# A change to a kernel

A Trainium2 kernel in Tile for eight cores. Each change is traced through the code before it is run; then its result is given, and at the end why.

## The inputs

From the reference program:

~~~python
D_MODEL = 1024
BATCH = 1
SEQ = 2048
DEPTH = 1
CHUNK = 64
HEAD_DIM = 64
N_HEADS_A = 8
N_HEADS_B = 8
D_A = N_HEADS_A * HEAD_DIM
D_B = N_HEADS_B * HEAD_DIM
D_MIX = D_A + D_B
N_LEFT_CHUNKS = 8
BAND_CHUNKS = N_LEFT_CHUNKS + 1
REL_CLIP = 128
Q_BLOCK = 128
D_FF = 2816
CONV_WIDTH = 3
LN_EPS = 1e-5
DEEPNORM_ALPHA = (2.0 * DEPTH) ** 0.25
DEEPNORM_BETA = (8.0 * DEPTH) ** -0.25
PROJ_COLS = 3 * D_A + N_HEADS_A + 3 * D_B
SPLITS = (D_A, 2 * D_A, 3 * D_A, 3 * D_A + N_HEADS_A,
          3 * D_A + N_HEADS_A + D_B, 3 * D_A + N_HEADS_A + 2 * D_B)
kernel_name = "hymba_style_fox_chunkband_convffn_deepnorm"
_drawn_inputs = setup_float32
def setup_float32(seed: int = 0) -> dict:
    key = jax.random.key(0)
    ks = jax.random.split(key, 16)
    f32 = jnp.float32
    x = jax.random.normal(ks[0], (BATCH, SEQ, D_MODEL), f32)
    col_scale = np.ones((PROJ_COLS,), np.float32)
    col_scale[2 * D_A:3 * D_A] = DEEPNORM_BETA
    col_scale[SPLITS[5]:] = DEEPNORM_BETA
    w_in = jax.random.normal(ks[1], (DEPTH, D_MODEL, PROJ_COLS), f32) * (D_MODEL ** -0.5) * jnp.asarray(col_scale)
    b_forget = jax.random.uniform(ks[2], (DEPTH, N_HEADS_A), f32, 2.0, 5.0)
    rel_bias = jax.random.normal(ks[3], (DEPTH, N_HEADS_B, 2 * REL_CLIP + 1), f32) * 0.5
    w_out = jax.random.normal(ks[4], (DEPTH, D_MIX, D_MODEL), f32) * (D_MIX ** -0.5) * DEEPNORM_BETA
    ln1_g = 1.0 + 0.05 * jax.random.normal(ks[5], (DEPTH, D_MODEL), f32)
    ln1_b = 0.02 * jax.random.normal(ks[6], (DEPTH, D_MODEL), f32)
    w_up = jax.random.normal(ks[7], (DEPTH, D_MODEL, 2 * D_FF), f32) * (D_MODEL ** -0.5)
    conv_w = jax.random.normal(ks[8], (DEPTH, CONV_WIDTH, 2 * D_FF), f32) * (CONV_WIDTH ** -0.5)
    conv_b = 0.02 * jax.random.normal(ks[9], (DEPTH, 2 * D_FF), f32)
    w_down = jax.random.normal(ks[10], (DEPTH, D_FF, D_MODEL), f32) * (D_FF ** -0.5) * DEEPNORM_BETA
    ln2_g = 1.0 + 0.05 * jax.random.normal(ks[11], (DEPTH, D_MODEL), f32)
    ln2_b = 0.02 * jax.random.normal(ks[12], (DEPTH, D_MODEL), f32)
    return {"x": x, "w_in": w_in, "b_forget": b_forget, "rel_bias": rel_bias, "w_out": w_out,
            "ln1_g": ln1_g, "ln1_b": ln1_b, "w_up": w_up, "conv_w": conv_w, "conv_b": conv_b,
            "w_down": w_down, "ln2_g": ln2_g, "ln2_b": ln2_b}
def setup_float32(seed=0):
    import zlib
    import numpy as np
    out = dict(_drawn_inputs(seed))
    spreads = {}
    factors = {'rel_bias': 7.119, 'conv_b': 6.395, 'ln2_b': 2.892}
    for name, (base, spread) in spreads.items():
        noise = np.random.default_rng([zlib.crc32(name.encode()), seed]).standard_normal(out[name].shape)
        drawn = base * np.exp(spread * noise) if base else spread * noise
        out[name] = __import__('jax').numpy.asarray(drawn.astype(out[name].dtype))
    for name, factor in factors.items():
        out[name] = (out[name] * factor).astype(out[name].dtype)
    return out
def setup_inputs():
    return {k: jnp.asarray(v).astype(jnp.bfloat16) for k, v in setup_float32(0).items()}
~~~

## The kernel

This version passes the check below.

~~~python
import math
import numpy as np
import concourse.bass as bass
import concourse.tile as tile
from concourse import act_sets, mybir
from concourse.kernels.custom_comms.mesh import tile_mesh_allgather_device
from concourse.replica_groups import get_cc_xor_peer_info
F32 = mybir.dt.float32
BF = mybir.dt.bfloat16
I32 = mybir.dt.int32
AF = mybir.ActivationFunctionType
OP = mybir.AluOpType
ALPHA = 2.0 ** 0.25
EPS = 1e-5
GROUPS = [list(range(8))]
N_PAIR = 22
EARLY = 12
EXP_LN_SET = [s.name for s in act_sets.SETS].index("natural_log_exp_and_others")
AXES = ("core_a", "core_b", "hbm")
def input_shard_spec():
    return {
        "rel_bias": (None, AXES, None),
        "b_forget": (None, AXES),
    }
def kernel(tc, ins, outs):
    nc = tc.nc
    x = ins["x"][0]
    w_in = ins["w_in"][0]
    w_out = ins["w_out"][0]
    w_up = ins["w_up"][0]
    w_down = ins["w_down"][0]
    out = outs[0][0]
    pid = nc.partition_id()
    KB = 1024
    pools = []
    def pool(**kw):
        p = tc.tile_pool(**kw)
        pools.append(p)
        return p.__enter__()
    man = pool(name="man", bufs=1)
    cst = pool(name="cst", bufs=1)
    wk = pool(name="wk", bufs=2)
    sf = pool(name="sf", bufs=1)
    ps = pool(name="ps", bufs=1, space=bass.MemoryType.PSUM)
    xT = man.tile([128, 8, 2064], BF, name="xT", offset=0)
    wd_a = man.tile([128, 16, 1024], BF, name="wd_a", offset=0)
    wd_b = man.tile([128, 6, 1024], BF, name="wd_b", offset=33 * KB)
    base = 45 * KB
    QA = man.tile([128, 2048], BF, name="QA", offset=base)
    KA = man.tile([128, 2048], BF, name="KA", offset=base + 4 * KB)
    QB = man.tile([128, 2048], BF, name="QB", offset=base + 8 * KB)
    KBt = man.tile([128, 2048], BF, name="KBt", offset=base + 12 * KB)
    V = man.tile([128, 16, 130], BF, name="V", offset=base + 16 * KB)
    QAs, KAs, QBs, KBs = ([t[:, i * 512:(i + 1) * 512] for i in range(4)] for t in (QA, KA, QB, KBt))
    Vs = [V[:, 4 * i:4 * i + 4, :] for i in range(4)]
    base_p = base + 20 * KB + 256
    n_p = 4
    PAs = [man.tile([128, 16, 128], BF, name=f"PA{i}", offset=base_p + i * 5376) for i in range(n_p)]
    PBs = [man.tile([128, 5, 128], BF, name=f"PB{i}", offset=base_p + i * 5376 + 4096) for i in range(n_p)]
    def tl(t4, i):
        return t4[i // 4][:, (i % 4) * 128:(i % 4) * 128 + 128]
    n_late = N_PAIR - EARLY
    late_bytes = n_late * 4 * KB
    end_p = max(base_p + n_p * 5376, base + late_bytes)
    wu_late = [
        man.tile([128, 8, 2, 128], BF, name=f"wul{i}", offset=base + i * 4 * KB) for i in range(n_late)
    ]
    off = (end_p + 31) // 32 * 32
    wo = man.tile([128, 8, 1024], BF, name="wo", offset=off)
    every = man.tile([128, 8, 1024], BF, name="every", offset=off)
    off += 16 * KB
    wu_early = man.tile([128, 8, 2, EARLY * 128], BF, name="wue", offset=off)
    off += EARLY * 4 * KB
    wq = man.tile([128, 8, 128], BF, name="wq", offset=off)
    wk_ = man.tile([128, 8, 128], BF, name="wk_", offset=off + 2 * KB)
    wv = man.tile([128, 8, 129], BF, name="wv", offset=off + 4 * KB)
    rT = man.tile([128, 8, 130], F32, name="rT", offset=off)
    r2s = [man.tile([128, 1024], F32, name=f"r2f{b}", offset=off) for b in range(2)]
    off += 6176
    ident = cst.tile([128, 128], BF, name="ident")
    nc.gpsimd.memset(ident[:], 0.0)
    nc.gpsimd.affine_select(ident[:], ident[:], pattern=[[-1, 128]], compare_op=OP.not_equal, fill=1.0,
                            base=0, channel_multiplier=1)
    tri = cst.tile([128, 128], F32, name="tri")
    nc.gpsimd.memset(tri[:], 1.0)
    nc.gpsimd.affine_select(tri[:], tri[:], pattern=[[1, 128]], compare_op=OP.is_ge, fill=0.0,
                            base=0, channel_multiplier=-1)
    onesf = cst.tile([128, 128], F32, name="onesf")
    nc.gpsimd.memset(onesf[:], 1.0)
    ones_m = cst.tile([128, 128], BF, name="ones_m")
    nc.gpsimd.memset(ones_m[:], 1.0 / 1024.0)
    mhalf = cst.tile([128, 1], F32, name="mhalf")
    nc.gpsimd.memset(mhalf[:], -0.5)
    eps_t = cst.tile([128, 1], F32, name="eps_t")
    nc.gpsimd.memset(eps_t[:], EPS / (ALPHA * ALPHA))
    bias_n = sf.tile([128, 2176], BF, name="bias_n")
    nc.vector.memset(bias_n[:, 0:512], 0.0)
    nc.scalar.add_instruction(mybir.InstLoadActFuncSet(
        name=nc.get_next_instruction_name(), act_func_set_id=EXP_LN_SET, engine=mybir.EngineType.Activation))
    def wslice(c0, n, reg_mult):
        return w_in[:, bass.ds(pid * reg_mult + c0, n)].rearrange("(k p) c -> p k c", p=128)
    nc.scalar.dma_start(wq[:, :, 0:64], wslice(0, 64, 64))
    nc.scalar.dma_start(wk_[:, :, 0:64], wslice(512, 64, 64))
    nc.scalar.dma_start(wq[:, :, 64:128], wslice(1544, 64, 64))
    nc.scalar.dma_start(wk_[:, :, 64:128], wslice(2056, 64, 64))
    nc.scalar.dma_start(wv[:, :, 128:129], wslice(1536, 1, 1))
    nc.scalar.dma_start(wv[:, :, 0:64], wslice(1024, 64, 64))
    nc.scalar.dma_start(wv[:, :, 64:128], wslice(2568, 64, 64))
    nc.vector.memset(xT[:, :, 0:16], 0.0)
    for h in range(2):
        for kk in range(8):
            nc.sync.dma_start(xT[:, kk, 16 + h * 1024:16 + (h + 1) * 1024],
                              x[h * 1024:(h + 1) * 1024, kk * 128:(kk + 1) * 128], transpose=True)
    bfg = cst.tile([128, 1], BF, name="bfg")
    nc.gpsimd.dma_start(bfg[:], ins["b_forget"][0:1, 0:1].broadcast_to([128, 1]))
    rb_skew = nc.dram_tensor("rb_skew", [128, 400], BF)
    nc.gpsimd.dma_start(rb_skew[:, 0:257], ins["rel_bias"][0].broadcast_to([128, 257]))
    nc.gpsimd.dma_start(rb_skew[:, 257:384], ins["rel_bias"][0, 0:1, 0:127].broadcast_to([128, 127]))
    c_far = cst.tile([128, 1], BF, name="c_far")
    nc.gpsimd.dma_start(c_far[:], ins["rel_bias"][0, 0:1, 256:257].broadcast_to([128, 1]))
    bt_raw = cst.tile([128, 256], BF, name="bt_raw")
    nc.gpsimd.dma_start(bt_raw[:], bass.AP(rb_skew[:, :].tensor, 128, [[399, 128], [1, 256]]))
    BT = cst.tile([128, 256], F32, name="BT")
    nc.gpsimd.tensor_scalar(BT[:], bt_raw[:], c_far[:], None, OP.subtract)
    nc.gpsimd.affine_select(BT[:], BT[:], pattern=[[-1, 256]], compare_op=OP.is_ge, fill=0.0,
                            base=128, channel_multiplier=1)
    nc.gpsimd.memset(BT[64:128, 0:64], -30000.0)
    cwr = cst.tile([44, 4, 128], BF, name="cwr")
    nc.sync.dma_start(cwr[:, 0:3, :], ins["conv_w"][0].rearrange("j (t c) -> t j c", c=128))
    nc.sync.dma_start(cwr[:, 3, :], ins["conv_b"][0].rearrange("(t c) -> t c", c=128))
    lnr = cst.tile([8, 2, 128], BF, name="lnr")
    nc.sync.dma_start(lnr[:, 0, :], ins["ln1_g"][0].rearrange("(t c) -> t c", c=128))
    nc.sync.dma_start(lnr[:, 1, :], ins["ln1_b"][0].rearrange("(t c) -> t c", c=128))
    msk_np = np.ones((8, 128), np.float32)
    msk_np[0] = 0.0
    msk_t = nc.inline_tensor(msk_np, name="halo_mask")
    hmask = cst.tile([128, 1], F32, name="hmask")
    nc.sync.dma_start(hmask[:], msk_t[bass.ds(pid, 1), :].rearrange("a p -> p a"))
    g2 = cst.tile([128, 1024], BF, name="g2")
    b2 = cst.tile([128, 1024], BF, name="b2")
    big = []
    def load(dst, src):
        i = nc.sync.dma_start(dst, src)
        if len(big) >= 2:
            tc.add_manual_dep(i.ins, big[-2].ins.name,
                              mybir.DependencyInfo(mybir.DependencyClass.Sync, mybir.DependencyReason.DATA),
                              reason="pace")
        big.append(i)
    def load_up(f):
        for vg in range(2):
            c0 = vg * 2816 + f * 128
            src = w_up[:, c0:c0 + (256 if f < EARLY else 128)].rearrange("(k p) c -> p k c", p=128)
            if f < EARLY:
                load(wu_early[:, :, vg, f * 128:f * 128 + (256 if f < EARLY else 128)], src)
            else:
                load(wu_late[f - EARLY][:, :, vg, :], src)
    def load_down(f):
        t = wd_a[:, f:f + 2, :] if f < 16 else wd_b[:, f - 16:f - 14, :]
        load(t, w_down[f * 128:(f + 2) * 128, :].rearrange("(k p) c -> p k c", p=128))
    def load_first():
        for c in range(2):
            for hh in range(2):
                load(wo[hh * 64:(hh + 1) * 64, :, c * 512:(c + 1) * 512],
                     w_out[hh * 512:(hh + 1) * 512, c * 512:(c + 1) * 512].rearrange("(r p) c -> p r c", p=64))
        for f in range(0, 8, 2):
            load_up(f)
    def load_second():
        load(g2[:], ins["ln2_g"][0:1, :].broadcast_to([128, 1024]))
        load(b2[:], ins["ln2_b"][0:1, :].broadcast_to([128, 1024]))
        for f in range(0, 8, 2):
            load_down(f)
        for f in range(8, EARLY, 2):
            load_up(f)
            load_down(f)
        for f in range(12, N_PAIR, 2):
            load_down(f)
    cw = cst.tile([128, 4, 44], F32, name="cw")
    ln1 = cst.tile([128, 2, 8], F32, name="ln1")
    def param_transposes():
        cw_ps = ps.tile([128, 4, 64], BF, tag="o", bufs=2, name="cw_ps")
        for j in range(4):
            nc.tensor.transpose(cw_ps[:, j, 0:44], cwr[:, j, :], ident[0:44, 0:44])
        ln_ps = ps.tile([128, 2, 64], BF, tag="o", bufs=2, name="ln_ps")
        for j in range(2):
            nc.tensor.transpose(ln_ps[:, j, 0:8], lnr[:, j, :], ident[0:8, 0:8])
        nc.vector.tensor_scalar(cw[:, :, 0:22], cw_ps[:, :, 0:22], 1.0 / ALPHA, None, OP.mult)
        nc.vector.tensor_copy(cw[:, :, 22:44], cw_ps[:, :, 22:44])
        nc.vector.tensor_copy(ln1[:], ln_ps[:, :, 0:8])
    for i in range(4):
        nc.gpsimd.memset(Vs[i][:, :, 64:65], 1.0)
        nc.gpsimd.memset(Vs[i][:, :, 129:130], 1.0)
        nc.gpsimd.memset(QBs[i][0:64, :], 0.0)
    Fz = cst.tile([128, 16], F32, name="Fz")
    lf = cst.tile([128, 16], F32, name="lf")
    incl = cst.tile([128, 16], F32, name="incl")
    excl = cst.tile([128, 16], F32, name="excl")
    bff = cst.tile([128, 1], F32, name="bff")
    nc.vector.tensor_copy(bff[:], bfg[:])
    fq = cst.tile([128, 2, 70, 16], BF, name="fq")
    nc.vector.memset(fq[:, 0, :, :], 0.0)
    nc.vector.memset(fq[:, 0, 67:70, :], 1.0)
    nc.vector.memset(fq[:, 1, :, :], 0.0)
    nc.vector.memset(fq[:, 1, 64:67, :], -1.0)
    nident = cst.tile([128, 128], BF, name="nident")
    nc.vector.tensor_scalar(nident[:], ident[:], -1.0, None, OP.mult)
    ones16 = cst.tile([128, 16], F32, name="ones16")
    nc.vector.memset(ones16[:], 1.0)
    def qk_mm(i, kk, dq, dk):
        t0 = 16 + i * 512
        nc.tensor.matmul(dq[:], wq[:, kk, :], xT[:, kk, t0:t0 + 512], start=kk == 0, stop=kk == 7)
        nc.tensor.matmul(dk[:], wk_[:, kk, :], xT[:, kk, t0:t0 + 512], start=kk == 0, stop=kk == 7)
    def v_mm(t, kk, dst, first):
        t0 = 16 + t * 128
        nc.tensor.matmul(dst, xT[:, kk, t0:t0 + 128], wv[:, kk, 0:128], start=(kk == 0 and first), stop=kk == 7,
                         skip_group_check=True)
    def qk_out(i, dq, dk):
        nc.scalar.activation(QAs[i][0:64, :], dq[0:64, :], AF.Copy, scale=0.125)
        nc.vector.tensor_copy(KBs[i][:], dk[:])
        nc.scalar.activation(QBs[i][64:128, :], dq[64:128, :], AF.Copy, scale=0.125)
        nc.scalar.copy(KAs[i][0:64, :], dk[0:64, :])
    def v_out(t0, n, src):
        i, u = divmod(t0, 4)
        nc.vector.tensor_copy(Vs[i][:, u:u + n, :].rearrange("p t (a c) -> p t a c", a=2)[:, :, :, 0:64],
                              src.rearrange("p t (a c) -> p t a c", a=2))
    def f_mm(t, kk, dst):
        t0 = 16 + t * 128
        nc.tensor.matmul(dst[:, t % 8:t % 8 + 1], xT[:, kk, t0:t0 + 128], wv[:, kk, 128:129],
                         start=kk == 0 and t % 8 == 0, stop=kk == 7, skip_group_check=True)
    def proj_first():
        s_q = [ps.tile([128, 512], F32, tag="s", bufs=4, name=f"pq{c}") for c in range(2)]
        s_k = [ps.tile([128, 512], F32, tag="s", bufs=4, name=f"pk{c}") for c in range(2)]
        v_d = [ps.tile([128, 512], F32, tag="d", bufs=2, name=f"pv{c}") for c in range(2)]
        f0 = ps.tile([128, 8], F32, tag="o", bufs=2, name="f0")
        lag = 4
        for kk in range(8):
            for c in range(2):
                qk_mm(c, kk, s_q[c], s_k[c])
            if kk >= lag:
                for t in range(8):
                    f_mm(t, kk - lag, f0)
            if kk >= 6:
                for t in range(4):
                    v_mm(t, kk - 6, v_d[0][:, t * 128:(t + 1) * 128], t == 0)
        for kk in range(8 - lag, 8):
            for t in range(8):
                f_mm(t, kk, f0)
        nc.vector.tensor_scalar(Fz[:, 0:8], f0[:], bff[:], None, OP.add)
        for kk in range(2, 8):
            for t in range(4):
                v_mm(t, kk, v_d[0][:, t * 128:(t + 1) * 128], t == 0)
        for kk in range(4):
            for t in range(4):
                v_mm(4 + t, kk, v_d[1][:, t * 128:(t + 1) * 128], t == 0)
        cum_chain(0, 8)
        qk_out(0, s_q[0], s_k[0])
        v_out(0, 4, v_d[0][:].rearrange("p (t c) -> p t c", c=128))
        for kk in range(4, 8):
            for t in range(4):
                v_mm(4 + t, kk, v_d[1][:, t * 128:(t + 1) * 128], t == 0)
        qk_out(1, s_q[1], s_k[1])
        v_out(4, 4, v_d[1][:].rearrange("p (t c) -> p t c", c=128))
    def proj_quarter(i):
        dq = ps.tile([128, 512], F32, tag="d", bufs=2, name=f"pq{i}")
        dk = ps.tile([128, 512], F32, tag="d", bufs=2, name=f"pk{i}")
        for kk in range(8):
            qk_mm(i, kk, dq, dk)
        qk_out(i, dq, dk)
        for t0, n in ((0, 3), (3, 1)):
            v = ps.tile([128, 512], F32, tag="d", bufs=2, name=f"pv{i}{t0}")
            for t in range(n):
                x0 = 16 + (4 * i + t0 + t) * 128
                for kk in range(8):
                    nc.tensor.matmul(v[:, t * 129:(t + 1) * 129], xT[:, kk, x0:x0 + 128], wv[:, kk, :],
                                     start=kk == 0, stop=kk == 7)
            src = v[:, 0:n * 129].rearrange("p (t c) -> p t c", c=129)
            v_out(4 * i + t0, n, src[:, :, 0:128])
            c = 4 * i + t0
            nc.vector.tensor_scalar(Fz[:, c:c + n], src[:, :, 128], bff[:], None, OP.add)
    def cum_chain(c0, n):
        c = slice(c0, c0 + n)
        ab = wk.tile([128, n], F32, name=f"ab{n}", bufs=1)
        nc.scalar.activation(ab[:], Fz[:, c], AF.Abs)
        ex = wk.tile([128, n], F32, name=f"ex{n}", bufs=1)
        nc.scalar.activation(ex[:], ab[:], AF.Exp, scale=-1.0)
        lg = wk.tile([128, n], F32, name=f"lg{n}", bufs=1)
        nc.scalar.activation(lg[:], ex[:], AF.Ln, bias=1.0)
        nc.vector.scalar_tensor_tensor(lf[:, c], Fz[:, c], 0.0, lg[:], OP.min, OP.subtract)
        nc.vector.tensor_tensor_scan(incl[:, c], ones16[:, c], lf[:, c], incl[:, c0 - 1:c0] if c0 else 0.0, OP.mult, OP.add)
        nc.vector.tensor_tensor(excl[:, c], incl[:, c], lf[:, c], OP.subtract)
        c_ps = ps.tile([128, n], F32, tag="o", bufs=2, name="c_ps")
        nc.tensor.matmul(c_ps[:], tri[:], lf[:, c], start=True, stop=False)
        nc.tensor.matmul(c_ps[:], onesf[:], excl[:, c], start=False, stop=True)
        nc.vector.tensor_copy(fq[:, 0, 64, c], c_ps[:])
        r1 = wk.tile([128, n], F32, name=f"r1{n}", bufs=1)
        nc.vector.tensor_tensor(r1[:], c_ps[:], fq[:, 0, 64, c], OP.subtract)
        nc.vector.tensor_copy(fq[:, 0, 65, c], r1[:])
        nc.vector.tensor_tensor(fq[:, 0, 66, c], r1[:], fq[:, 0, 65, c], OP.subtract)
        nc.vector.tensor_copy(fq[:, 1, 67:70, c], fq[:, 0, 64:67, c])
    def augment(i):
        for a, dst, idn in ((0, QAs[i], ident), (1, KAs[i], nident)):
            aug = ps.tile([128, 512], F32, tag="o", bufs=2, name=f"aug{i}{a}")
            for t in range(4):
                nc.tensor.matmul(aug[0:70, t * 128:(t + 1) * 128], fq[:, a, :, i * 4 + t], idn[:],
                                 start=True, stop=True)
            if a == 0:
                nc.vector.tensor_copy(dst[64:70, :], aug[64:70, :])
            else:
                nc.scalar.copy(dst[64:70, :], aug[64:70, :])
    xres = cst.tile([128, 8, 2, 130], BF, name="xres")
    def take_residual(b):
        nc.gpsimd.tensor_copy(xres[:, :, b, :], xT[:, :, bass.ds(pid * 128 + (b * 1024 + 14), 130)])
    ys = [cst.tile([128, 8, 130], BF, name=f"ys{b}") for b in range(2)]
    yr = [cst.tile([128, 8, 130], BF, name=f"yr{b}") for b in range(2)]
    nc.vector.memset(ys[0][:, 0, 0:2], 0.0)
    recs = [cst.tile([128, 8, 2], F32, name=f"recs{b}") for b in range(2)]
    def attention(qt):
        qa = tl(QAs, qt)
        qb = tl(QBs, qt)
        PA = PAs[qt % n_p]
        PB = PBs[qt % n_p]
        for g in range(0, qt + 1, 4):
            n = min(4, qt + 1 - g)
            s = ps.tile([128, 512], F32, tag="s", bufs=4, name="sA")
            for i in range(n):
                kt = g + i
                nc.tensor.matmul(s[:, i * 128:(i + 1) * 128], tl(KAs, kt)[0:70, :], qa[0:70, :],
                                 start=True, stop=True)
            nc.scalar.activation(PA[:, g:g + n, :].rearrange("p a b -> p (a b)"), s[:, 0:n * 128], AF.Exp)
        nc.gpsimd.affine_select(PA[:, qt, :], PA[:, qt, :], pattern=[[1, 128]], compare_op=OP.is_ge, fill=0.0,
                                base=0, channel_multiplier=-1)
        kts = [qt - i for i in range(5) if qt - i >= 0]
        s = ps.tile([128, 512], F32, tag="s", bufs=4, name="sB")
        near = kts[:2]
        for i, kt in enumerate(near):
            nc.tensor.matmul(s[:, i * 128:(i + 1) * 128], tl(KBs, kt), qb,
                             start=True, stop=True)
        nn = len(near) * 128
        nc.vector.tensor_tensor(s[:, 0:nn], s[:, 0:nn], BT[:, 0:nn], OP.add)
        nc.scalar.activation(PB[:, 0:len(near), :].rearrange("p a b -> p (a b)"), s[:, 0:nn], AF.Exp)
        far = kts[2:]
        if far:
            s2 = ps.tile([128, 512], F32, tag="s", bufs=4, name="sB2")
            for i, kt in enumerate(far):
                nc.tensor.matmul(s2[:, i * 128:(i + 1) * 128], tl(KBs, kt), qb,
                                 start=True, stop=True)
            nc.scalar.activation(PB[:, 2:2 + len(far), :].rearrange("p a b -> p (a b)"), s2[:, 0:len(far) * 128], AF.Exp)
        if len(kts) == 5:
            nc.gpsimd.memset(PB[0:64, 4, 64:128], 0.0)
        o = ps.tile([128, 2, 128], F32, tag="d" if qt >= 12 else "o", bufs=2, name="o")
        for kt in range(qt + 1):
            nc.tensor.matmul(o[:, 0, 0:65], PA[:, kt, :], Vs[kt // 4][:, kt % 4, 0:65], start=kt == 0, stop=kt == qt)
        for i, kt in enumerate(kts):
            nc.tensor.matmul(o[:, 1, 0:65], PB[:, i, :], Vs[kt // 4][:, kt % 4, 65:130], start=i == 0, stop=i == len(kts) - 1)
        b, S = divmod(qt, 8)
        rec = recs[b][:, S, :].unsqueeze(2)
        nc.vector.reciprocal(rec, o[:, :, 64:65])
        y = wk.tile([128, 2, 64], BF, name="y")
        nc.vector.scalar_tensor_tensor(y[:], o[:, :, 0:64], 1.0 / ALPHA, rec.broadcast_to([128, 2, 64]),
                                       OP.mult, OP.mult)
        yt = ps.tile([128, 128], BF, tag="o", bufs=2, name="yt")
        nc.tensor.transpose(yt[:], y[:].rearrange("p a b -> p (a b)"), ident[:])
        nc.vector.tensor_copy(ys[b][:, S, 2:130], yt[:])
        if qt < 15:
            b1, S1 = divmod(qt + 1, 8)
            nc.vector.tensor_copy(ys[b1][:, S1, 0:2], yt[:, 126:128])
    R_LO, R_HI, NEG = 1e-20, 1e20, -1e30
    ENGS = [mybir.EngineType.PE, mybir.EngineType.Activation, mybir.EngineType.DVE, mybir.EngineType.Pool, mybir.EngineType.SP]
    bads = {}
    def count_unsafe(b):
        r = recs[b][:].rearrange("p a b -> p (a b)")
        lo = wk.tile([128, 16], F32, name="lo", bufs=1)
        nc.vector.tensor_scalar(lo[:], r, R_LO, None, OP.is_ge)
        cnt = wk.tile([128, 1], F32, name="cnt", bufs=1)
        nc.vector.scalar_tensor_tensor(lo[:], r, R_HI, lo[:], OP.is_le, OP.mult, accum_out=cnt[:])
        tot = ps.tile([1, 1], F32, tag="o", bufs=2, name="tot")
        nc.tensor.matmul(tot[:], cnt[:], onesf[:, 0:1], start=True, stop=True)
        bads[b] = cst.tile([1, 1], I32, name=f"bad{b}")
        nc.vector.tensor_scalar(bads[b][:], tot[:], -1.0, 2048.0, OP.mult, OP.add)
    def f32_halves(t):
        v = t[:].rearrange("p a b -> p (a b)").bitcast(F32)
        return v[:, 0:512], v[:, 512:1024]
    qa_c = sf.tile([128, 128], BF, name="qa_c")
    qb_c = sf.tile([128, 128], BF, name="qb_c")
    mx = sf.tile([128, 4], F32, name="mx")
    nm = sf.tile([128, 1], F32, name="nm")
    pos = sf.tile([128, 3, 16], F32, name="pos")
    lim = sf.tile([128, 3], F32, name="lim")
    rec_s = sf.tile([128, 2, 1], F32, name="rec_s")
    y_s = sf.tile([128, 2, 64], BF, name="y_s")
    def safe_batch(b):
        s_sb, msk = f32_halves(PAs[2])
        col, rest = f32_halves(PAs[3])
        near, identf = rest[:, 0:256], rest[:, 256:384]
        Pn = PAs[1]
        PT = PAs[0]
        if b == 1:
            nc.gpsimd.tensor_copy(cw[:, 3, :], cw[:, 3, :])
        nc.gpsimd.iota(col, pattern=[[1, 512]], base=0, channel_multiplier=0,
                       allow_small_or_imprecise_dtypes=True)
        for j, (cm, base_, extra) in enumerate(((1, 1, 0.0), (0, 64, 64.0), (0, -512, 64.0))):
            nc.gpsimd.iota(pos[:, j, :], pattern=[[128, 16]], base=base_, channel_multiplier=cm,
                           allow_small_or_imprecise_dtypes=True)
            if extra:
                nc.vector.tensor_scalar(pos[64:128, j, :], pos[64:128, j, :], extra, None, OP.add)
        nc.vector.tensor_copy(identf, ident[:])
        nats = []
        for i in range(2):
            t = ps.tile([128, 128], F32, tag="o", bufs=2, name="nat")
            nc.tensor.matmul(t[:], BT[:, i * 128:(i + 1) * 128], identf, start=True, stop=True)
            nats.append(t)
        for i in range(2):
            nc.vector.tensor_copy(near[:, (1 - i) * 128:(2 - i) * 128], nats[i][:])
        with tc.For_i(0, 8, 1) as iv:
            qt = iv + 8 * b
            nc.vector.tensor_copy(qa_c[0:70, :], QA[0:70, bass.ds(qt * 128, 128)])
            nc.vector.tensor_copy(qb_c[:], QB[:, bass.ds(qt * 128, 128)])
            nc.vector.memset(bias_n[:], 0.0)
            nc.vector.tensor_copy(bias_n[:, bass.ds(qt * 128, 256)], near)
            om = ps.tile([128, 512], F32, tag="o", bufs=2, name="o_s")
            o = om[:, 0:256].rearrange("p (a c) -> p a c", a=2)
            tp = om[:, 256:512].bitcast(BF).rearrange("p (a c) -> p a c", a=4)
            for a in range(2):
                def logits(g):
                    ks = slice(g * 512, (g + 1) * 512)
                    s_ = ps.tile([128, 512], F32, tag="o", bufs=2, name="s_n")
                    if a == 0:
                        nc.tensor.matmul(s_[:], qa_c[0:70, :], KA[0:70, ks], start=True, stop=True)
                    else:
                        nc.tensor.matmul(s_[:], qb_c[:], KBt[:, ks], start=True, stop=True)
                    nc.vector.tensor_scalar(lim[:], pos[:, :, bass.ds(qt, 1)].rearrange("p a b -> p (a b)"),
                                            -512.0 * g, None, OP.add)
                    nc.vector.tensor_scalar(msk, col, lim[:, a:a + 1], NEG, OP.is_ge, OP.mult)
                    nc.vector.tensor_tensor(s_sb, s_[:], msk, OP.add)
                    if a == 1:
                        nc.vector.tensor_scalar(msk, col, lim[:, 2:3], NEG, OP.is_lt, OP.mult)
                        nc.vector.tensor_tensor(s_sb, s_sb, msk, OP.add)
                        nc.vector.tensor_tensor(s_sb, s_sb, bias_n[:, 128 + g * 512:640 + g * 512], OP.add)
                for g in range(2 * b + 2):
                    logits(g)
                    nc.vector.tensor_reduce(mx[:, g:g + 1], s_sb, mybir.AxisListType.X, OP.max)
                nc.vector.tensor_reduce(nm[:], mx[:, 0:2 * b + 2], mybir.AxisListType.X, OP.max)
                nc.vector.tensor_scalar(nm[:], nm[:], -1.0, None, OP.mult)
                for g in range(2 * b + 2):
                    logits(g)
                    nc.scalar.activation(Pn[:, 4 * g:4 * g + 4, :].rearrange("p a b -> p (a b)"), s_sb, AF.Exp,
                                         bias=nm[:])
                    for j in range(4):
                        nc.tensor.transpose(tp[:, j, :], Pn[:, 4 * g + j, :], ident[:])
                    nc.vector.tensor_copy(PT[:, 4 * g:4 * g + 4, :], tp)
                for kt in range(8 * b + 8):
                    nc.tensor.matmul(o[:, a, 0:65], PT[:, kt, :], V[:, kt, a * 65:a * 65 + 65],
                                     start=kt == 0, stop=kt == 8 * b + 7)
            nc.vector.reciprocal(rec_s[:], o[:, :, 64:65])
            nc.vector.scalar_tensor_tensor(y_s[:], o[:, :, 0:64], 1.0 / ALPHA, rec_s[:].broadcast_to([128, 2, 64]),
                                           OP.mult, OP.mult)
            yt = ps.tile([128, 128], BF, tag="o", bufs=2, name="yt_s")
            nc.tensor.transpose(yt[:], y_s[:].rearrange("p a b -> p (a b)"), ident[:])
            nc.vector.tensor_copy(ys[b][:, bass.ds(iv, 1), 2:130].rearrange("p a b -> p (a b)"), yt[:])
        nc.vector.tensor_copy(ys[b][:, 1:8, 0:2], ys[b][:, 0:7, 128:130])
        if b == 0:
            nc.vector.tensor_copy(ys[1][:, 0, 0:2], ys[0][:, 7, 128:130])
        else:
            warm_gelu(y_s[:, 1, 63:64])
    def warm_gelu(src):
        dummy = wk.tile([128, 1], F32, name="dummy", bufs=1)
        nc.scalar.activation(dummy[:], src, AF.Gelu_apprx_tanh)
    def guard(b):
        n_bad = nc.values_load(bads[b][:], engines=ENGS, min_val=0, max_val=2048)
        with tc.If(n_bad > 0):
            safe_batch(b)
    def exchange(b):
        with tc.collective(replica_groups=GROUPS, shared_outs=[yr[b][:]], sems=1) as cc:
            (recv,) = cc.sems
            inc = cc.remote_dma_broadcast_einops(yr[b][:], ys[b][:], remote_sem=recv,
                                                 rearrange="R p S f -> S p R f")
            cc.wait_inc(recv, inc, acquire=[yr[b][:]])
    def rsqrt(dst, v, shape):
        sh = wk.tile(shape, I32, name=f"rs_i{shape[1]}", bufs=1)
        nc.vector.tensor_scalar(sh[:], v.bitcast(I32), 1, None, OP.logical_shift_right)
        yi = wk.tile(shape, I32, name=f"rs_y{shape[1]}", bufs=1)
        nc.vector.tensor_scalar(yi[:], sh[:], -1.0, float(0x5F3759DF), OP.mult, OP.add)
        cur = yi[:].bitcast(F32)
        for it in range(2):
            yield
            a = wk.tile(shape, F32, name=f"rs_a{shape[1]}", bufs=1)
            nc.vector.tensor_tensor(a[:], cur, cur, OP.mult)
            nc.vector.scalar_tensor_tensor(a[:], a[:], -0.5, v, OP.mult, OP.mult)
            nxt = dst if it == 1 else wk.tile(shape, F32, name=f"rs_n{shape[1]}{it}", bufs=1)[:]
            nc.vector.scalar_tensor_tensor(nxt, a[:], 1.5, cur, OP.add, OP.mult)
            cur = nxt
    EPS_S = EPS / (ALPHA * ALPHA)
    x1T = [cst.tile([128, 8, 130], BF, name=f"x1T{b}") for b in range(2)]
    def outproj_ln(b):
        rbf = wk.tile([128, 8, 130], BF, tag="rbf", name="rbf", bufs=1)
        for g in range(3):
            n = 3 if g < 2 else 2
            op = ps.tile([128, 3, 130], F32, tag="o", bufs=2, name="op")
            for i in range(n):
                m = g * 3 + i
                for R in range(8):
                    nc.tensor.matmul(op[:, i, :], wo[:, R, m * 128:(m + 1) * 128], yr[b][:, R, :],
                                     start=R == 0, stop=False)
                nc.tensor.matmul(op[:, i, :], ident[:], xres[:, m, b, :], start=False, stop=True)
            nc.scalar.copy(rT[:, g * 3:g * 3 + n, :], op[:, 0:n, :])
            nc.vector.tensor_copy(rbf[:, g * 3:g * 3 + n, :], op[:, 0:n, :])
            yield
        mean = ps.tile([128, 130], F32, tag="o", bufs=2, name="mean")
        for m in range(8):
            nc.tensor.matmul(mean[:], ones_m[:], rbf[:, m, :], start=m == 0, stop=m == 7)
        sq = wk.tile([128, 8, 130], BF, tag="rbf", name="sq", bufs=1)
        for h in range(2):
            hs = slice(4 * h, 4 * h + 4)
            nc.vector.tensor_tensor(rT[:, hs, :], rT[:, hs, :], mean[:].unsqueeze(1).broadcast_to([128, 4, 130]),
                                    OP.subtract)
            nc.scalar.activation(sq[:, hs, :], rT[:, hs, :], AF.Square)
            yield
        var = ps.tile([128, 130], F32, tag="o", bufs=2, name="var")
        for m in range(8):
            nc.tensor.matmul(var[:], ones_m[:], sq[:, m, :], start=m == 0, stop=m == 7)
        rstd = wk.tile([128, 130], F32, name="rstd", bufs=1)
        ve = wk.tile([128, 130], F32, name="ve", bufs=1)
        nc.scalar.activation(ve[:], var[:], AF.Ln, bias=eps_t[:])
        nc.scalar.activation(rstd[:], ve[:], AF.Exp, scale=-0.5)
        yield
        for h in range(2):
            hs = slice(4 * h, 4 * h + 4)
            nc.vector.tensor_tensor(rT[:, hs, :], rT[:, hs, :], rstd[:].unsqueeze(1).broadcast_to([128, 4, 130]),
                                    OP.mult)
            for m in range(4 * h, 4 * h + 4):
                if m % 2:
                    nc.gpsimd.tensor_scalar(x1T[b][:, m, :], rT[:, m, :], ln1[:, 0, m:m + 1], ln1[:, 1, m:m + 1],
                                            OP.mult, OP.add)
                else:
                    nc.vector.tensor_scalar(x1T[b][:, m, :], rT[:, m, :], ln1[:, 0, m:m + 1], ln1[:, 1, m:m + 1],
                                            OP.mult, OP.add)
            if h == 0:
                yield
        if b == 0:
            nc.vector.tensor_scalar(x1T[b][:, :, 0:2], x1T[b][:, :, 0:2], hmask[:], None, OP.mult)
    def outproj_ln_late(b):
        rbf = wk.tile([128, 8, 130], BF, tag="rbf", name="rbf", bufs=1)
        for g in range(3):
            n = 3 if g < 2 else 2
            op = ps.tile([128, 3, 130], F32, tag="o", bufs=2, name="op")
            for i in range(n):
                m = g * 3 + i
                for R in range(8):
                    nc.tensor.matmul(op[:, i, :], wo[:, R, m * 128:(m + 1) * 128], yr[b][:, R, :],
                                     start=R == 0, stop=False)
                nc.tensor.matmul(op[:, i, :], ident[:], xres[:, m, b, :], start=False, stop=True)
            nc.scalar.copy(rbf[:, g * 3:g * 3 + n, :], op[:, 0:n, :])
            nc.scalar.copy(rT[:, g * 3:g * 3 + n, :], op[:, 0:n, :])
            yield
        mean = ps.tile([128, 130], F32, tag="o", bufs=2, name="mean")
        for m in range(8):
            nc.tensor.matmul(mean[:], ones_m[:], rbf[:, m, :], start=m == 0, stop=m == 7)
        ms = wk.tile([128, 130], F32, tag="rs_a130", name="mean_s", bufs=1)
        nc.vector.tensor_copy(ms[:], mean[:])
        halves = [slice(0, 4), slice(4, 8)]
        for hs_ in halves:
            nc.gpsimd.tensor_tensor(rT[:, hs_, :], rT[:, hs_, :], ms[:].unsqueeze(1).broadcast_to([128, 4, 130]),
                                    OP.subtract)
        yield
        sq = wk.tile([128, 8, 130], BF, tag="rbf", name="sq", bufs=1)
        for hs_ in halves:
            yield
            nc.scalar.activation(sq[:, hs_, :], rT[:, hs_, :], AF.Square)
        yield
        var = ps.tile([128, 130], F32, tag="o", bufs=2, name="var")
        for m in range(8):
            nc.tensor.matmul(var[:], ones_m[:], sq[:, m, :], start=m == 0, stop=m == 7)
        ve = wk.tile([128, 130], F32, name="ve", bufs=1)
        nc.vector.tensor_scalar(ve[:], var[:], EPS_S, None, OP.add)
        rstd = wk.tile([128, 130], F32, name="rstd", bufs=1)
        yield from rsqrt(rstd[:], ve[:], [128, 130])
        for hs_ in halves:
            nc.gpsimd.tensor_tensor(rT[:, hs_, :], rT[:, hs_, :], rstd[:].unsqueeze(1).broadcast_to([128, 4, 130]),
                                    OP.mult)
            for m in range(hs_.start, hs_.start + 2):
                nc.gpsimd.tensor_scalar(x1T[b][:, m, :], rT[:, m, :], ln1[:, 0, m:m + 1], ln1[:, 1, m:m + 1],
                                        OP.mult, OP.add)
        yield
        yield
        yield
        for hs_ in halves:
            for m in range(hs_.start + 2, hs_.stop):
                nc.scalar.activation(x1T[b][:, m, :], rT[:, m, :], AF.Identity, scale=ln1[:, 0, m:m + 1],
                                     bias=ln1[:, 1, m:m + 1])
            yield
    def wup_tile(kk, vg, f):
        if f < EARLY:
            return wu_early[:, kk, vg, f * 128:(f + 1) * 128]
        return wu_late[f - EARLY][:, kk, vg, :]
    def wdn_tile(f, n):
        t = wd_a[:, f, :] if f < 16 else wd_b[:, f - 16, :]
        return t[:, n * 512:(n + 1) * 512]
    def load_late():
        for f in range(EARLY, N_PAIR):
            load_up(f)
    LAG = 4
    pieces = [slice(i * 256, i * 256 + 256) for i in range(4)]
    def peer(arm, r):
        return get_cc_xor_peer_info(arm.logical + r, r, node_id_4=arm.node_id_4).peer_dma_mask
    acc = {0: [], 1: []}
    hs = {}
    us = {}
    def residual(b):
        for n in range(2):
            acc[b].append(ps.tile([128, 512], F32, tag="do"[b], bufs=2, name=f"acc{b}{n}"))
            for m in range(4):
                nc.tensor.matmul(acc[b][n][:, m * 128:(m + 1) * 128], x1T[b][:, 4 * n + m, 2:130], ident[:],
                                 start=m == 0, stop=False, skip_group_check=True)
    def up(b, f, tag="s"):
        us[b, f] = {}
        for vg in (1, 0):
            u = ps.tile([128, 130], F32, tag=tag, bufs={"s": 4, "d": 2}[tag], name="vu"[vg] + "p")
            for kk in range(8):
                nc.tensor.matmul(u[:], wup_tile(kk, vg, f), x1T[b][:, kk, :], start=kk == 0, stop=kk == 7)
            us[b, f][vg] = u
    cv = {}
    def conv_start(st, vg):
        b, f = st
        t = wk.tile([128, 128], F32, name=f"cv{vg}", bufs=3)
        ch = vg * 22 + f
        nc.scalar.activation(t[:], us[st][vg][:, 2:130], AF.Identity, scale=cw[:, 2, ch:ch + 1],
                             bias=cw[:, 3, ch:ch + 1])
        cv[st, vg] = t
    def conv_tap(st, vg, j):
        b, f = st
        ch = vg * 22 + f
        t = cv[st, vg]
        nc.vector.scalar_tensor_tensor(t[:], us[st][vg][:, j:j + 128], cw[:, j, ch:ch + 1], t[:], OP.mult, OP.add)
    def gelu(st):
        ge = wk.tile([128, 128], F32, name="ge", bufs=3)
        nc.scalar.activation(ge[:], cv[st, 1][:], AF.Gelu_apprx_tanh)
        cv[st, 2] = ge
    def gate(st):
        h = wk.tile([128, 128], BF, name="h", bufs=6)
        nc.vector.tensor_tensor(h[:], cv[st, 0][:], cv[st, 2][:], OP.mult)
        hs[st] = h
    def conv(st, prev):
        conv_start(st, 1)
        conv_start(st, 0)
        conv_tap(st, 1, 1)
        if prev:
            gelu(prev)
            conv_tap(prev, 0, 0)
        conv_tap(st, 1, 0)
        if prev:
            gate(prev)
        conv_tap(st, 0, 1)
    def conv_end(st):
        gelu(st)
        seen = wk.tile([128, 1], F32, name="seen", bufs=1)
        nc.vector.tensor_copy(seen[:], cv[st, 2][:, 0:1])
        conv_tap(st, 0, 0)
        gate(st)
    def down(b, f):
        if f == 0:
            residual(b)
        h = hs.pop((b, f))
        for n in range(2):
            nc.tensor.matmul(acc[b][n][:], h[:], wdn_tile(f, n), start=False, stop=f == N_PAIR - 1,
                             skip_group_check=True)
    def ffn_all():
        steps = [(b, f) for b in range(2) for f in range(N_PAIR)]
        ahead = 3
        warm_gelu(recs[1][:, 7, 1:2])
        for i, st in enumerate(steps[:ahead]):
            up(*st, tag="s" if i < 2 else "d")
        guard(1)
        exchange(1)
        load_late()
        ln_parts = outproj_ln_late(1)
        norm_parts = norm_first()
        with tc.manual_schedule(engines=set(ENGS[:4])):
            for i, st in enumerate(steps):
                if i >= ahead:
                    up(*st)
                conv(st, steps[i - 1] if i else None)
                if i >= LAG:
                    down(*steps[i - LAG])
                if i >= 7:
                    next(ln_parts, None)
                if i >= N_PAIR + LAG - 1:
                    next(norm_parts, None)
            conv_end(steps[-1])
            dummy = wk.tile([128, 1], F32, name="dummy", bufs=1)
            nc.scalar.copy(dummy[:], hs[steps[-1]][:, 0:1])
            nc.scalar.activation(dummy[:], dummy[:], AF.Sqrt, scale=0.0, bias=eps_t[:])
            for st in steps[-LAG:]:
                down(*st)
    def moments(b):
        st = wk.tile([128, 2, 6], F32, name="st")
        for n in range(2):
            nc.vector.bn_stats(st[:, n, :], acc[b][n][:])
        mv = wk.tile([128, 2], F32, name="mv")
        nc.vector.bn_aggr(mv[:], st[:].rearrange("p a b -> p (a b)"))
        return mv
    def rows(b):
        return out[b * 1024:(b + 1) * 1024, :].rearrange("(r p) f -> p r f", p=128)
    ot = wk.tile([128, 1024], BF, name="ot", bufs=1)
    ot1 = yr[0][:].rearrange("p a b -> p (a b)")[:, 0:1024]
    def norm_first():
        r2 = r2s[0]
        st = wk.tile([128, 2, 6], F32, name="st")
        for n in range(2):
            nc.vector.bn_stats(st[:, n, :], acc[0][n][:])
            yield
            yield
        mv = wk.tile([128, 2], F32, name="mv")
        nc.vector.bn_aggr(mv[:], st[:].rearrange("p a b -> p (a b)"))
        rstd = wk.tile([128, 1], F32, name="rstd2")
        nc.vector.tensor_scalar(rstd[:], mv[:, 1:2], EPS_S, None, OP.add)
        nc.gpsimd.tensor_tensor(rstd[:], rstd[:], mhalf[:], OP.pow)
        yield
        yield
        nb = wk.tile([128, 1], F32, name="nb")
        nc.vector.scalar_tensor_tensor(nb[:], mv[:, 0:1], -1.0, rstd[:], OP.mult, OP.mult)
        for n in range(4):
            ns = slice(n * 256, (n + 1) * 256)
            nc.scalar.activation(r2[:, ns], acc[0][n // 2][:, n % 2 * 256:n % 2 * 256 + 256], AF.Identity,
                                 scale=rstd[:], bias=nb[:])
            yield
        nc.gpsimd.tensor_tensor(r2[:], r2[:], g2[:], OP.mult)
        nc.gpsimd.tensor_tensor(ot[:], r2[:], b2[:], OP.add)
        tile_mesh_allgather_device(tc, every[:], ot[:], "R p f -> S p R f", replica_groups=GROUPS)
        nc.sync.dma_start(rows(0), every[:])
    def norm_last():
        r2 = r2s[1]
        with tc.manual_schedule(engines={mybir.EngineType.DVE}):
            mv = moments(1)
            rstd = wk.tile([128, 1], F32, name="rstd2")
            nc.scalar.activation(rstd[:], mv[:, 1:2], AF.Sqrt, bias=eps_t[:])
            for i, p in enumerate(pieces):
                a = acc[1][p.start // 512][:, p.start % 512:p.start % 512 + p.stop - p.start]
                nc.vector.scalar_tensor_tensor(r2[:, p], a, mv[:, 0:1], g2[:, p], OP.subtract, OP.mult)
                if i == 0:
                    nc.vector.reciprocal(rstd[:], rstd[:])
                nc.vector.scalar_tensor_tensor(ot1[:, p], r2[:, p], rstd[:], b2[:, p], OP.mult, OP.add)
        with tc.collective(replica_groups=GROUPS, shared_outs=[every[:]], sems=len(pieces)) as cc:
            for arm in tc.SwitchCoreId([mybir.EngineType.Pool]):
                rank = arm.logical % 8
                if rank == 0:
                    cc.wait_entry_barrier(synchronizes=[])
                    total = sum(peer(arm, r).bit_count() for r in range(1, 8))
                    for n, p in enumerate(pieces):
                        cc.wait_inc(cc.sems[n], total, acquire=[every[:, 1:8, p]])
                    continue
                to = get_cc_xor_peer_info(arm.logical, rank, node_id_4=arm.node_id_4)
                for n, p in enumerate(pieces):
                    cc.remote_dma(every[:, rank, p], ot1[:, p], remote_sem=cc.sems[n],
                                  pid=to.peer_pid, routing_id=to.peer_routing_id, dma_engine_mask=to.peer_dma_mask)
        for n in range(2):
            nc.scalar.dma_start(rows(1)[:, 0, n * 512:(n + 1) * 512], ot1[:, n * 512:(n + 1) * 512])
        for p in pieces:
            nc.sync.dma_start(rows(1)[:, 1:8, p], every[:, 1:8, p])
    with tc.manual_schedule(engines={mybir.EngineType.PE}):
        warm = ps.tile([128, 512], F32, tag="o", bufs=2, name="warm")
        for _ in range(16):
            nc.tensor.matmul(warm[:], ones_m[:], bias_n[:, 0:512], start=True, stop=True)
        proj_first()
    load_first()
    take_residual(0)
    augment(0)
    augment(1)
    for qt in range(8):
        attention(qt)
    count_unsafe(0)
    proj_quarter(2)
    guard(0)
    exchange(0)
    cum_chain(8, 4)
    augment(2)
    take_residual(1)
    load_second()
    param_transposes()
    proj_quarter(3)
    attention(8)
    cum_chain(12, 4)
    attention(9)
    augment(3)
    attention(10)
    for _ in outproj_ln(0):
        pass
    for qt in range(11, 16):
        attention(qt)
    count_unsafe(1)
    ffn_all()
    norm_last()
    for p in reversed(pools):
        p.__exit__(None, None, None)
~~~

## The check

Each version is built for the chip and then run in the instruction-level simulator with its race detector on. The run must end, and the outputs must be finite and agree with the reference within bounds. A version can fail by a data race, a semaphore race, a deadlock, NaN or inf, wrong values, a read of memory that it has not written, or a refusal by the build. The simulator fills memory that was never written with NaN and refuses most reads of bytes that still belong to an earlier tile. Tile gives a tile its slot at its first write; tiles of one tag take their slots in the order in which the code first writes them, while other ready work may be reordered; a deadlock over slots is found when the kernel is built.

## Change 1, to the kernel above

~~~diff
--- before.py
+++ after.py
@@ -70,6 +70,7 @@
     every = man.tile([128, 8, 1024], BF, name="every", offset=off)
     off += 16 * KB
     wu_early = man.tile([128, 8, 2, EARLY * 128], BF, name="wue", offset=off)
+    every1 = man.tile([128, 8, 1024], BF, name="every1", offset=off)
     off += EARLY * 4 * KB
     wq = man.tile([128, 8, 128], BF, name="wq", offset=off)
     wk_ = man.tile([128, 8, 128], BF, name="wk_", offset=off + 2 * KB)
@@ -682,6 +683,8 @@
                     down(*steps[i - LAG])
                 if i >= 7:
                     next(ln_parts, None)
+                if i == 2 * N_PAIR - 8:
+                    nc.gpsimd.memset(every1[:].rearrange("p a b -> p (a b)").bitcast(F32), 0.0)
                 if i >= N_PAIR + LAG - 1:
                     next(norm_parts, None)
             conv_end(steps[-1])
@@ -738,23 +741,23 @@
                 if i == 0:
                     nc.vector.reciprocal(rstd[:], rstd[:])
                 nc.vector.scalar_tensor_tensor(ot1[:, p], r2[:, p], rstd[:], b2[:, p], OP.mult, OP.add)
-        with tc.collective(replica_groups=GROUPS, shared_outs=[every[:]], sems=len(pieces)) as cc:
+        with tc.collective(replica_groups=GROUPS, shared_outs=[every1[:]], sems=len(pieces)) as cc:
             for arm in tc.SwitchCoreId([mybir.EngineType.Pool]):
                 rank = arm.logical % 8
                 if rank == 0:
                     cc.wait_entry_barrier(synchronizes=[])
                     total = sum(peer(arm, r).bit_count() for r in range(1, 8))
                     for n, p in enumerate(pieces):
-                        cc.wait_inc(cc.sems[n], total, acquire=[every[:, 1:8, p]])
+                        cc.wait_inc(cc.sems[n], total, acquire=[every1[:, 1:8, p]])
                     continue
                 to = get_cc_xor_peer_info(arm.logical, rank, node_id_4=arm.node_id_4)
                 for n, p in enumerate(pieces):
-                    cc.remote_dma(every[:, rank, p], ot1[:, p], remote_sem=cc.sems[n],
+                    cc.remote_dma(every1[:, rank, p], ot1[:, p], remote_sem=cc.sems[n],
                                   pid=to.peer_pid, routing_id=to.peer_routing_id, dma_engine_mask=to.peer_dma_mask)
         for n in range(2):
             nc.scalar.dma_start(rows(1)[:, 0, n * 512:(n + 1) * 512], ot1[:, n * 512:(n + 1) * 512])
         for p in pieces:
-            nc.sync.dma_start(rows(1)[:, 1:8, p], every[:, 1:8, p])
+            nc.sync.dma_start(rows(1)[:, 1:8, p], every1[:, 1:8, p])
     with tc.manual_schedule(engines={mybir.EngineType.PE}):
         warm = ps.tile([128, 512], F32, tag="o", bufs=2, name="warm")
         for _ in range(16):
~~~

### Trace

1. The diff, in order.
 - Hunk 1: new name `every1`, [128, 8, 1024] BF, in pool `man` at the offset of `wu_early`, before `off += EARLY * 4 * KB`.
 - Hunk 2: a Pool memset of `every1` seen as F32, in `ffn_all` when `i == 2 * N_PAIR - 8`.
 - Hunk 3: the last collective takes `every1` as `shared_outs`, `acquire` target, `remote_dma` destination and source of the four final `nc.sync` stores. No PSUM tag or semaphore count changes.

2. Bytes. `base` = 46080 and `base_p` = 46080 + 20480 + 256 = 66816. Four P slots end at 88320, above 87040 for the late weights, and 88320 is a multiple of 32. `wo` and `every` hold 88320 to 104704. `wu_early` is 8·2·1536·2 = 49152 bytes, 104704 to 153856. `every1` is 16384 bytes, 104704 to 121088, wholly inside it. No growth. The overlap covers kk 0, 1 and part of kk 2 of the early weights, for every f below 12.

3. Is any early weight still needed after the memset? The condition gives i = 36. Steps 0 to 2 are issued by `up` before the loop, and later ones by `if i >= ahead: up(*st)` at their own i. Step 22 is (1,0), step 33 is (1,11), step 36 is (1,14). `wup_tile` reads `wu_early` only for f < 12, so the last read is at i = 33. At i = 36 the PE reads `wu_late[2]`. All later steps to 43 also use `wu_late`. The memset follows every reader in program order, so the tile access history makes it wait for those matmuls.

4. Does a load write that range late? `load_up` for f = 0, 2, 4, 6 sits in `load_first`, and for 8, 10 in `load_second`, whose 256 columns end at 1536. `load_late` goes to `wu_late`. Nothing returns to these bytes.

5. Memset operand: 8·1024 BF becomes 4096 F32 per partition, 16384 bytes, starting at 104704, a multiple of 4. The target is SBUF, legal for Pool. It fills all eight rows.

6. Neighbours on Pool. `norm_parts` starts at i = 25. Its yields consume 25 to 28 for `bn_stats`, 29 and 30 after the `pow`, 31 to 34 for the four activations. At i = 35 the two Pool tensor ops, the all-gather and the `rows(0)` store are issued, and the generator ends. The memset comes next at i = 36. Could it close a cycle? It waits for PE work from i = 33 at the latest. Work ahead on Pool needs peers to reach the same all-gather, which precedes their own memset. No cycle appears.

7. Who supplies the bytes read by `nc.sync.dma_start(rows(1)[:, 1:8, p], every1[:, 1:8, p])`? On rank 0 the seven peers send `ot1[:, p]` to slots 1 to 7, and `wait_inc(..., total, acquire=...)` covers each piece. On ranks 1 to 7 no peer sends anything. Formerly they read gathered batch-0 rows in `every`; here they read zeros from the memset. Both are finite, initialised bytes, and both differ from the true second half, so the checked second half can only be rank 0's. Slot 0 is stored from `ot1`, not from `every1`.

8. Can a peer's write land before rank 0's memset, or before its last early matmul? The collective names `every1[:]` in `shared_outs`, so readiness hangs on its earlier accesses. The memset is one, and it waits for the matmuls. `synchronizes=[]` is unchanged; its internals are not printed. `remote_dma` sits inside the collective on the senders.

9. Which waits vanish with `every`? The last collective formerly followed the `rows(0)` store that read `every`. That store now reads a buffer nobody overwrites, so it needs no such wait. Could the last collective overlap the all-gather on semaphores? It has `sems=len(pieces)` of its own, and `exchange(1)` and the all-gather already use unrelated output buffers. The Pool arms stay after the all-gather, since the memset comes after it in Pool's order and the collective's readiness hangs on the memset. The allocator for these semaphores is not shown.

10. `ot1` lies over `yr[0]`, last read by `outproj_ln(0)`, and its sends and stores are unchanged. `r2s[1]` and the `wo` overlap with `every` are untouched. The Trainium skill says DVE and GpSimd can block each other over the shared SBUF port; for the memset that affects time only.

11. Forecast: the riskiest new access is the peers' write over former `wu_early` bytes. It is closed by the memset at i = 36, after the last reader at i = 33, and by `shared_outs=[every1[:]]`. A small doubt stays on the unseen collective internals. A pass is expected.

Verdict before the run: it passes the check (chance of passing: 88 in 100).

### Result

The version passed the check.

## Why change 1 passed

A near version read memory that it had not written, or went out of bounds:

~~~text
concourse.bass_interp.WorkerFailure: Worker process crashed during simulation: 2 (exit code 1), 3 (exit code 1), 4 (exit code 1), 5 (exit code 1), 6 (exit code 1), 7 (exit code 1), 8 (exit code 1)
Worker 2 raised RuntimeError: Attempt to read data for sbuf tensor every1_145 (id: 35) accessed memory that's potentially conflicting with
- wue_144 (line 72, id: 34)
(The other workers' errors are in this exception's `raised`, and on stderr.)
~~~

From that version to this one:

~~~diff
--- before.py
+++ after.py
@@ -684,4 +684,6 @@
                 if i >= 7:
                     next(ln_parts, None)
+                if i == 2 * N_PAIR - 8:
+                    nc.gpsimd.memset(every1[:].rearrange("p a b -> p (a b)").bitcast(F32), 0.0)
                 if i >= N_PAIR + LAG - 1:
                     next(norm_parts, None)
~~~

The weakest place is the final `nc.sync.dma_start(rows(1)[:, 1:8, p], every1[:, 1:8, p])`, which runs on every core. Only the `rank == 0` arm expects data in slots 1 to 7. The other seven arms only send, all to rank 0, so without the memset nothing writes `every1` on those seven cores, and its bytes 104704 to 121088 lie inside `wu_early`.

The added `nc.gpsimd.memset(every1[:]...bitcast(F32), 0.0)` writes all 16384 bytes per partition under the new name. It is issued at i = 36, after the last `up` that reads `wu_early`, i = 33 for (1, 11), so the tracked reads order it.

The near version differs only by that memset. Its message says a read of `every1` touched bytes still belonging to `wue`. Workers 2 to 8 crashed and worker 1 is not listed; only worker 2's error is printed. If workers count from 1, these are likely ranks 1 to 7, the cores that receive nothing.

The deciding rule comes from the message and the check's text: for most reads, bytes must be written under the new name before they are read. `wait_inc` writes nothing itself; it makes rank 0's later reads of the acquired slots wait for the peers' increments. What a chip would store without the memset is not run; the bytes would likely be old weights, in rows that rank 0 alone supplies.

The trace in hindsight. The forecast was right, and step 7 decided it: ranks 1 to 7 receive nothing, so the memset supplies the bytes that their stores read. Steps 2, 3 and 6 recount correctly: 104704 to 121088, last early read at i = 33, all-gather issued at i = 35, memset at i = 36. Step 11 ranks the peers' write into rank 0 as riskiest, while the near version's message shows the local read on the other cores was the place that broke. Step 8 rests partly on the unprinted meaning of `synchronizes=[]`, and step 9 on an unprinted semaphore allocator; the pass settles both doubts for this simulated run only.

To carry over. When a collective's destination moves to a new name over another tile's bytes, check each core that reads it but receives nothing, and find the write under the new name that comes after the old tile's last reader.
